# A change to a kernel

A Trainium2 kernel in raw Bass. Each change is traced through the code before it is run; then its result is given, and at the end why.

## The inputs

From the reference program:

~~~python
D_MODEL = 1024
BATCH = 1
SEQ = 256
DEPTH = 2
N_MIXERS = 3
N_HEADS = 8
HEAD_DIM = D_MODEL // N_HEADS
ROT_DIM = HEAD_DIM // 4
ROPE_THETA = 500000.0
MOBA_BLOCK = 256
MOBA_TOPK = 3
Q_CHUNK = 16
POOL_WINDOWS = (2, 4, 8, 16)
N_POOL_GROUPS = len(POOL_WINDOWS)
POOL_GROUP_DIM = D_MODEL // N_POOL_GROUPS
CONV_WIDTH = 3
D_FF = 4 * D_MODEL
NORM_EPS = 1e-6
NEG_INF = -1e30
CHUNK = 64
N_A_LAYERS = DEPTH // 2
N_B_LAYERS = DEPTH - N_A_LAYERS
MLA_HEADS = 8
Q_LORA = 384
KV_LORA = 256
NOPE_DIM = 128
ROPE_DIM = 64
V_DIM = 128
ROPE_THETA_2 = 10000.0
Q_BLOCK = 128
B_HEADS = 16
B_HEAD_DIM = 64
LEFT_CHUNKS = 8
BAND = (LEFT_CHUNKS + 1) * CHUNK
MAX_REL = 256
REL_TABLE = MAX_REL + CHUNK
D_FF_2 = -(-8 * D_MODEL // (3 * 256)) * 256
EPS = 1e-6
_drawn_inputs = setup_inputs
def setup_inputs(seed=0):
    out = dict(first_inputs(seed))
    for name, value in second_inputs(seed + 1).items():
        if name != "x":
            out[name + "_2"] = value
    return out
def setup_inputs(seed=0):
    import zlib
    import numpy as np
    out = dict(_drawn_inputs(seed))
    spreads = {}
    factors = {'norm_mix': 4.478, 'mla_g_q_2': 4.225, 'b_rel_table_2': 3.767}
    for name, (base, spread) in spreads.items():
        noise = np.random.default_rng([zlib.crc32(name.encode()), seed]).standard_normal(out[name].shape)
        drawn = base * np.exp(spread * noise) if base else spread * noise
        out[name] = __import__('jax').numpy.asarray(drawn.astype(out[name].dtype))
    for name, factor in factors.items():
        out[name] = (out[name] * factor).astype(out[name].dtype)
    return out
~~~

## The kernel

This version passes the check below. Parts that the changes do not touch are left out, as marked.

~~~python
from contextlib import ExitStack
import concourse.bass as bass
from concourse import mybir
F32 = mybir.dt.float32
F32R = mybir.dt.float32r
I32 = mybir.dt.int32
ALU = mybir.AluOpType
ACT = mybir.ActivationFunctionType
P = 128
T = 256
TT = T // P
D = 1024
KT = D // P
# ... lines 14 to 16 left out
SLOTS = 4
HALF = 512
FC = 256
EPS = 1e-6
# ... lines 21 to 35 left out
C_CHUNKED = C_CAUSAL + T
C_BAND = C_CHUNKED + T
# ... lines 38 to 41 left out
    def add(kind, n, width=W):
        first = len(CHUNKS)
# ... lines 44 to 46 left out
        first = len(CHUNKS)
# ... lines 48 to 54 left out
        first = len(CHUNKS)
# ... lines 56 to 61 left out
    at = {}
# ... lines 63 to 79 left out
AT = plan()
NCH = len(CHUNKS)
NM = DFF1 // FC
NF = DFF2 // FC
def place():
    ffn = {AT["ffn0"] + m for m in range(2, 3 * NF)} | {AT["ffn1"] + m for m in range(2, 3 * NF)}
    slot, prev, nth = [], [], []
    last = [-SLOTS + s for s in range(SLOTS)]
# ... lines 88 to 93 left out
        last[s] = c
# ... lines 95 to 97 left out
def due(cursor, w_o, h):
    return h >= 3 and PREV[cursor] < w_o + min(2, max(0, (h - 4) // 2))
# ... lines 100 to 103 left out
NORMS = ["mix0", "mlp0", "mix1", "mlp1", "final", "pre0", "lora", "post0", "fpre0", "fpost0",
         "kvsrc", "post1", "fpre1", "fpost1"]
NORM = {name: i for i, name in enumerate(NORMS)}
def two_blocks(nc, a, out):
    with ExitStack() as ctx:
        def sb(name, shape, dt=F32):
            return ctx.enter_context(nc.sbuf_tensor(name, shape, dt))
        def sem(name):
            return ctx.enter_context(nc.semaphore(name))
# ... lines 113 to 116 left out
        xs = sb("xs", [P, TT, D])
# ... lines 118 to 160 left out
        band = arena[:, 2048:2048 + 12 * P].rearrange("p (g n) -> p g n", n=3 * P)
# ... lines 162 to 167 left out
        chunked = const[:, C_CHUNKED:C_CHUNKED + T]
        inv = const[:, C_INV:C_INV + NA]
        const_band = const[:, C_BAND:C_BAND + 12 * P].rearrange("p (g n) -> p g n", n=3 * P)
        ps = ctx.enter_context(nc.psum_tensor("ps", [P, 8 * HALF], F32))
        def bank(b, lo=0, hi=HALF):
            return ps[:, b * HALF + lo:b * HALF + hi]
        w_loaded = [sem(f"w_loaded{s}") for s in range(SLOTS)]
        hi_ready = sem("hi_ready")
        lo_ready = sem("lo_ready")
        w_used = sem("w_used")
        row_loaded = [sem(f"row_loaded{s}") for s in range(ROW_SLOTS)]
        first_row_loaded = sem("first_row_loaded")
        first_half_loaded = sem("first_half_loaded")
# ... lines 181 to 199 left out
        x_ready = sem("x_ready")
        squares = sem("squares")
        var_ready = sem("var_ready")
        root_ready = sem("root_ready")
# ... lines 204 to 207 left out
        acc_part = sem("acc_part")
        pool_part = sem("pool_part")
        scale_ready = sem("scale_ready")
# ... lines 211 to 223 left out
        band_second = sem("band_scaled_second")
# ... lines 225 to 260 left out
        mlp = [Ffn("mlp0", AT["mlp0"]), Ffn("mlp1", AT["mlp1"])]
        ffn = [Ffn("ffn0", AT["ffn0"]), Ffn("ffn1", AT["ffn1"])]
        moba = Attn("moba", 8, 128.0 ** -0.5, 0)
        mla = Attn("mla", 8, 192.0 ** -0.5, 16)
        chk = Attn("chk", 16, 1.0, 32)
        mla.by_row = q_scale
# ... lines 267 to 274 left out
        ACC = {"wo": 0, "mlp0": 1, "mlp1": 2, "mwo": 3, "ffn0": 4, "bwo": 5, "ffn1": 6}
# ... lines 276 to 282 left out
        POSTS = {"post0": "fpre0", "fpost0": "kvsrc", "post1": "fpre1"}
# ... lines 284 to 356 left out
        def row(name, lo=0, hi=D):
            return rows[:, ROW[name] % ROW_SLOTS, lo:hi]
# ... lines 359 to 364 left out
        def _(sp):
# ... lines 366 to 370 left out
            def load_one(c):
                kind, i, width = CHUNKS[c]
                if kind in ("uq", "uqr"):
                    s, n = SLOT[c], QL // P
                    sp.wait_ge(lo_ready, PREV[c] + 1)
                    src = source(kind, i)
                    dst = raw[:, s, 0:width].rearrange("p (k h d) -> p k h d", k=n, d=src.shape[-1])
                    for k in range(n):
                        sp.dma_start(dst[:, k], src[:, k]).then_inc(w_loaded[s], 16)
                    return
                load(c, SLOT[c], source(kind, i), width, PREV[c] + 1 if PREV[c] >= 0 else None)
# ... lines 382 to 413 left out
            for layer in range(2):
                n0 = AT[f"ffn{layer}"]
                for m in range(4):
                    load_one(n0 + m)
                with sp.Fori(1, NF - 1) as i:
                    for j, src in enumerate((w_down2[layer, i - 1], w_gate2[layer, i + 1], w_up2[layer, i + 1])):
                        c = n0 + 4 + j
# ... lines 421 to 430 stand in the diff
                    sp.wait_ge(x_ready, 4 * 9 + 2 * t + h + 1)
                    cols = slice(h * HALF, (h + 1) * HALF)
                    sp.dma_start(out[0, t * P:(t + 1) * P, cols], x[:, t, cols]).then_inc(out_stored, 16)
            sp.wait_ge(out_stored, 16 * 2 * TT)
        BOTH = "both token tiles"
# ... lines 436 to 442 stand in the diff
            return squares_before(name) + (t + 1) * SUMS[name]
        @block.gpsimd
        def _(pool):
# ... lines 446 to 472 left out
            def premix_x(then):
                for t in range(TT):
                    nc.gpsimd.tensor_tensor(x_gained[then][:, t, :], x[:, t, :], row(then), ALU.mult)\
                        .then_inc(premixed, 1)
# ... lines 477 to 487 left out
            pool.wait_ge(ffn[0].lo_done, NF)
# ... lines 489 to 497 left out
        def split_stats(act, sum_squares, root, name, done, acc, quarters):
            for p in quarters:
                t, h = p // 2, p % 2
                act.wait_ge(*((acc_part, 3 * acc + p + 1) if p < 3 else (w_used, done)))
                if p >= 2:
                    act.wait_ge(squares, squares_before(name) + p - 1)
# ... lines 504 to 516 stand in the diff
            for b in range(2):
                act.wait_ge(heads_turned, 2 * i + b + 1)
                h = 4 * (n % 2) + 2 * b
                nc.scalar.activation(dst[:, h:h + 2, :].rearrange("p h t -> p (h t)"),
                                     bank(4 + 2 * (i % 2) + b), ACT.Copy).then_inc(heads_copied, 1)
# ... lines 522 to 526 left out
        def _(act):
            cursor = [0]
# ... lines 529 to 533 left out
            def hi_part(s, width, loaded, freed):
# ... lines 535 to 537 left out
                nc.scalar.activation(whi[:, s, 0:width], raw[:, s, 0:width], ACT.Copy).then_inc(hi_ready, 1)
# ... lines 539 to 541 left out
            half_done = [0]
            def hi_half():
                q = cursor[0]
                s, n = SLOT[q], half_done[0]
                if n == 0:
                    act.wait_ge(w_loaded[s], 16 * NTH[q])
                    act.wait_ge(w_used, PREV[q] + 1)
                ins = nc.scalar.activation(whi[:, s, n * D:(n + 1) * D], raw[:, s, n * D:(n + 1) * D], ACT.Copy)
                half_done[0] = 1 - n
                if n:
                    ins.then_inc(hi_ready, 1)
                    cursor[0] += 1
            def hi_next():
                if half_done[0]:
                    hi_half()
                    return
                q = cursor[0]
                if q == AT["pool"]:
                    act.wait_ge(pool_weighted, 1)
                hi_part(SLOT[q], CHUNKS[q][2], 16 * NTH[q], PREV[q] + 1 if PREV[q] >= 0 else None)
                cursor[0] += 1
            def sum_squares(name, t, src, width, col=0):
                nc.scalar.activation(junk[:, col * HALF:col * HALF + width], src, ACT.Square,
                                     accum_out=norm_stat(name, t, 0, col, col + 1)).then_inc(squares, 1)
            def root(name, t, width=1):
                count = 2 if t is BOTH else 1
                act.wait_ge(var_ready, 2 * NORM[name] + (2 if t is BOTH else t + 1))
                nc.scalar.activation(norm_stat(name, t, 2, 0, width), norm_stat(name, t, 1, 0, width),
                                     ACT.Sqrt).then_inc(root_ready, count)
            def stats(name, rooted=True):
                for t in range(TT):
                    act.wait_ge(x_ready, x_done(name, t))
# ... lines 574 to 584 left out
            def exponentials(at, h, buffer):
                act.wait_ge(at.maxed, h + 1)
                for t in range(TT):
                    lo, hi = (0, P) if t == 0 else (P, 3 * P)
                    c = at.col + 2 * h + t
                    nc.scalar.activation(probs[:, buffer, lo:hi], probs[:, buffer, lo:hi], ACT.Exp,
                                         bias=soft[:, 1, c:c + 1],
                                         scale=at.scale if at.by_row is None else at.by_row[:, 0, t:t + 1],
# ... lines 593 to 598 left out
            def copy_out(at, k):
                act.wait_ge(at.mixed, k + 1)
                nc.scalar.activation(act_hi[:, k, :], bank(7, 0, T), ACT.Copy).then_inc(at.o_hi, 1)
            def attention(at, w_o, fill):
                for h in range(at.heads + 3):
                    fill(h)
                    g = h - 2
                    if 0 <= g < at.heads:
                        copy_probs(at, g)
                    g = h - 3
                    if 0 <= g < at.heads:
# ... lines 610 to 616 stand in the diff
            def pair_step(at, j):
                for e in range(2):
                    if j:
# ... lines 620 to 626 stand in the diff
            def mlp_layer(f, layer):
                n0 = f.first
                def tail(i, first, last=False):
# ... lines 630 to 634 left out
                def copy_rest(value, b):
                    act.wait_ge(w_used, value)
                    nc.scalar.activation(by_token(up_sum), wide(b)[1], ACT.Copy).then_inc(f.rest_copied, 1)
# ... lines 638 to 658 left out
            def ffn_layer(f, name, post_name, done, acc):
                n0 = f.first
                def copy_rest(dst, value, b):
                    act.wait_ge(w_used, value)
                    nc.scalar.activation(by_token(dst), wide(b)[1], ACT.Copy).then_inc(f.rest_copied, 1)
# ... lines 664 to 668 left out
                def tail(i, first, last=False):
                    act.wait_ge(f.h_done, i + 1)
                    if not first and not last:
                        act.wait_ge(w_used, i * 3 + (n0 + 2))
                    nc.scalar.activation((last_hhi if last else hhi)[:, :, :].rearrange("p k t -> p (k t)"), hf, ACT.Copy)\
# ... lines 674 to 680 stand in the diff
                copy_turned(name, (2, 3))
# ... lines 682 to 706 left out
                cursor[0] = n0 + 31
# ... lines 708 to 713 stand in the diff
                preload(ACT.Sqrt)
                hi_before(n0 + 3 * (NF - 1))
            act.dma_start(rows[0:1, 0, :], row_source["mix0"].rearrange("a n -> a n")).then_inc(first_row_loaded, 16)
            def hi_part_of(c, h, landed, done):
                act.wait_ge(landed, 16)
                nc.scalar.activation(whi[:, SLOT[c], h * D:(h + 1) * D], raw[:, SLOT[c], h * D:(h + 1) * D],
                                     ACT.Copy).then_inc(done, 1)
# ... lines 721 to 758 left out
            for t in range(TT):
                for h in range(2):
                    p = 2 * t + h
                    act.wait_ge(x_ready, 4 * XR["mix1"] + p + 1)
                    if t:
                        act.wait_ge(squares, squares_before("mix1") + p - 1)
                    sum_squares("mix1", t, x[:, t, h * HALF:(h + 1) * HALF], HALF, h)
                root("mix1", t)
                if t == 0:
# ... lines 768 to 773 stand in the diff
            hi_before(AT["pool"])
            copy_turned("mlp1")
            stats("mlp1")
            mlp_layer(mlp[1], 1)
# ... lines 778 to 783 left out
            for t in range(TT):
                act.wait_ge(x_ready, x_done("pre0", t))
                act.wait_ge(squares, squares_after("pre0", t) - 1)
# ... lines 787 to 843 left out
            def last_heads(h):
# ... lines 845 to 873 left out
            for n in range(2):
# ... lines 875 to 879 left out
                nc.scalar.activation(V2[:, 0, n * HALF:(n + 1) * HALF], bank(2 * n), ACT.Copy,
                                     scale=norm_stat("kvsrc", 0, 6)).then_inc(vs_copied, 1)
            hi_before(AT["bq"] + 2)
            pair_step(chk, 0)
            hi_before(AT["bq"] + 3)
# ... lines 885 to 894 stand in the diff
            links = [0]
            def link(ins):
                links[0] += 1
                ins.then_inc(chain, 1)
                dve.wait_ge(chain, links[0])
            def lo_part(s, width, value):
                dve.wait_ge(hi_ready, value)
                nc.vector.tensor_tensor(wlo[:, s, 0:width], raw[:, s, 0:width], whi[:, s, 0:width].bitcast(F32),
                                        ALU.subtract).then_inc(lo_ready, 1)
            def lo_before(c):
                while cursor[0] < NCH and PREV[cursor[0]] < c:
                    lo_next()
            half_done = [0]
            def lo_half():
                q = cursor[0]
                s, n = SLOT[q], half_done[0]
                dve.wait_ge(hi_ready, q + 1)
                cols = slice(n * D, (n + 1) * D)
                ins = nc.vector.tensor_tensor(wlo[:, s, cols], raw[:, s, cols], whi[:, s, cols].bitcast(F32),
                                              ALU.subtract)
                half_done[0] = 1 - n
                if n:
                    ins.then_inc(lo_ready, 1)
                    cursor[0] += 1
            def lo_next():
                if half_done[0]:
                    lo_half()
                    return
                q = cursor[0]
                lo_part(SLOT[q], CHUNKS[q][2], q + 1)
                cursor[0] += 1
            def mean_square(name, t, widths=(D,), before=None):
                dve.wait_ge(squares, squares_after(name, 1 if t is BOTH else t))
                for tile in (range(TT) if t is BOTH and before else (t,)):
                    for i, w in enumerate(widths):
                        ins = nc.vector.tensor_scalar(norm_stat(name, tile, 1, i, i + 1),
                                                      norm_stat(name, tile, 0, i, i + 1),
                                                      norm_stat(before, tile, 4) if before else 1.0 / w, EPS,
                                                      ALU.mult, ALU.add)
                ins.then_inc(var_ready, 2 if t is BOTH else 1)
            def inverse_root(name, t, widths=(D,), mean=True, before=None):
                n = len(widths)
                def st(k, lo=0, hi=n):
                    return norm_stat(name, t, k, lo, hi)
# ... lines 939 to 982 left out
            def gained(name, p):
                h, t, cols = quarter(name, p)
                if p == 0:
                    wait_row(dve, name)
                level = TAKEN_AT.get(name, name)
                dve.wait_ge(x_ready, 4 * XR[level] + p + 1 if name in BY_QUARTERS + BY_TILES else x_done(name, t))
                nc.vector.tensor_tensor(xs[:, t, cols], x[:, t, cols], row(name)[:, cols], ALU.mult)\
                    .then_inc(xs_ready, 1)
                if p == 3:
                    dve.wait_ge(xs_ready, 4 * XSR[name] + 4)
                    if name not in TAKEN_AT:
                        release_row()
# ... lines 995 to 1003 left out
            def post_entry(name, before=None):
                then, start = POSTS[name], squares_before(name)
                def st(t, k, lo=0, hi=1):
                    return norm_stat(name, t, k, lo, hi)
                def factor(t):
                    return norm_stat(before, t, 4) if before else 1.0 / D
                def multiply(t, h):
                    cols = slice(h * HALF, (h + 1) * HALF)
                    nc.vector.tensor_tensor(y_turned[then][:, t, cols], bank(2 * t + h), both_rows[then][:, cols], ALU.mult)
# ... lines 1013 to 1022 left out
                def newton(t):
                    dve.wait_ge(root_ready, 2 * NORM[name] + t + 1)
                    link(nc.vector.reciprocal(st(t, 3), st(t, 2)))
                    link(nc.vector.scalar_tensor_tensor(out=st(t, 5), in0=st(t, 3), scalar=st(t, 1), in1=st(t, 3),
                                                        op0=ALU.mult, op1=ALU.mult))
                    link(nc.vector.tensor_scalar(st(t, 5), st(t, 5), -0.5, 1.5, ALU.mult, ALU.add))
                    if before:
                        link(nc.vector.scalar_tensor_tensor(out=st(t, 6), in0=st(t, 5),
                                                            scalar=norm_stat(before, t, 6), in1=st(t, 3),
                                                            op0=ALU.mult, op1=ALU.mult))
                    else:
                        link(nc.vector.tensor_tensor(st(t, 6), st(t, 5), st(t, 3), ALU.mult))
                def next_input(t, h):
                    cols = slice(h * HALF, (h + 1) * HALF)
                    nc.vector.scalar_tensor_tensor(out=xs[:, t, cols], in0=y_turned[then][:, t, cols], scalar=st(t, 6),
                                                   in1=x_gained[then][:, t, cols], op0=ALU.mult, op1=ALU.add)\
# ... lines 1039 to 1044 stand in the diff
                newton(0)
                next_input(0, 0)
# ... lines 1047 to 1057 left out
            def premix_x(name, t):
                then = POSTS[name]
                wait_row(dve, then)
                for h in range(2):
                    cols = slice(h * HALF, (h + 1) * HALF)
                    nc.vector.tensor_tensor(x_gained[then][:, t, cols], x[:, t, cols], row(then)[:, cols], ALU.mult)
            def premix_rows(name):
                then = POSTS[name]
                wait_row(dve, then)
                wait_row(dve, name)
                link(nc.vector.tensor_tensor(both_rows[then], row(name), row(then), ALU.mult))
            def update_x(name, t):
# ... lines 1070 to 1075 left out
                for h in range(2):
                    cols = slice(h * HALF, (h + 1) * HALF)
                    nc.vector.scalar_tensor_tensor(out=x[:, t, cols], in0=y_gained[:, t, cols],
                                                   scalar=norm_stat(name, t, 6), in1=x[:, t, cols],
# ... lines 1080 to 1098 stand in the diff
                    h, t, cols = quarter(name, p)
                    dve.wait_ge(*waits[p])
                    nc.vector.tensor_tensor(x[:, t, cols], x[:, t, cols], bank(2 * t + h), ALU.add)\
                        .then_inc(x_ready, 1)
# ... lines 1103 to 1143 left out
                ins.then_inc(at.normed, 1)
            def split_out(at, k):
# ... lines 1146 to 1152 stand in the diff
                        mask = masks(h)
                        dve.wait_ge(at.scored, h + 1)
                        maxima(at, h, mask, h % 3, 4 + h % 2)
                    g = h - 1
                    if 0 <= g < at.heads:
                        normalized(at, g, g % 3)
# ... lines 1159 to 1165 stand in the diff
                    mask = masks(2 * j + e)
                    dve.wait_ge(at.scored, j + 1)
# ... lines 1168 to 1177 left out
            def mlp_layer(f, between=None):
                n0, last = f.first, f is mlp[1]
                def square(i, b):
                    dve.wait_ge(f.rest_copied, i + 1)
                    nc.vector.tensor_tensor(by_token(up_sum), wide(b)[0], by_token(up_sum), ALU.add)\
                        .then_inc(f.summed, 1)
# ... lines 1184 to 1192 stand in the diff
                with dve.Fori(0, (NM - 2) // 2) as n:
                    for u in range(2):
# ... lines 1195 to 1205 left out
            def ffn_layer(f, name, post_name):
# ... lines 1207 to 1226 left out
                update_x(post_name, 0)
                sum_gate(0)
                update_x(post_name, 1)
# ... lines 1230 to 1238 stand in the diff
                scale_gate(1)
                lo_next()
# ... lines 1241 to 1253 left out
                cursor[0] = n0 + 31
                lo_next()
# ... lines 1256 to 1261 stand in the diff
                lo_before(n0 + 3 * (NF - 1))
            nc.vector.memset(scale_row[0:1, 0:P], 1.0).then_inc(ones_made, 1)
            def first_gained(p):
                h, t, cols = quarter("mix0", p)
                nc.vector.tensor_tensor(xs[:, t, cols], x[:, t, cols], bank(2 + h), ALU.mult).then_inc(xs_ready, 1)
            def lo_part_of(c, h, made, count, done):
                cols = slice(h * D, (h + 1) * D)
                dve.wait_ge(made, count)
                nc.vector.tensor_tensor(wlo[:, SLOT[c], cols], raw[:, SLOT[c], cols],
                                        whi[:, SLOT[c], cols].bitcast(F32), ALU.subtract).then_inc(done, 1)
            dve.wait_ge(first_row_spread, 1)
            dve.wait_ge(x_loaded, 16)
            dve.sem_inc(x_ready, 2)
# ... lines 1275 to 1315 left out
            def trig(table, lo, hi, heads):
                return table[:, :, lo:hi].unsqueeze(2).broadcast_to([P, TT, heads, hi - lo])
# ... lines 1318 to 1324 stand in the diff
                    .then_inc(qkv_v, 1)
# ... lines 1326 to 1353 left out
            def pool_entry():
                def st(t, k, lo=0, hi=1):
                    return norm_stat("mix1", t, k, lo, hi)
# ... lines 1357 to 1362 left out
                def variance(t):
# ... lines 1364 to 1367 left out
                    nc.vector.scalar_tensor_tensor(out=st(t, 1), in0=st(t, 0, 1, 2), scalar=1.0 / D,
                                                   in1=st(t, 1, 1, 2), op0=ALU.mult, op1=ALU.add)\
                        .then_inc(var_ready, 1)
                def newton(t):
                    dve.wait_ge(root_ready, 2 * NORM["mix1"] + t + 1)
                    link(nc.vector.reciprocal(st(t, 3), st(t, 2)))
                    link(nc.vector.scalar_tensor_tensor(out=st(t, 5), in0=st(t, 3), scalar=st(t, 1), in1=st(t, 3),
                                                        op0=ALU.mult, op1=ALU.mult))
                    link(nc.vector.tensor_scalar(st(t, 5), st(t, 5), -0.5, 1.5, ALU.mult, ALU.add))
                    return nc.vector.tensor_tensor(st(t, 6), st(t, 5), st(t, 3), ALU.mult)
# ... lines 1378 to 1382 left out
                newton(0).then_inc(scale_ready, 2)
                add(2)
# ... lines 1385 to 1395 stand in the diff
            for b in range(4):
                dve.wait_ge(act_hi_ready, 4 * ACTN["mix1"] + b + 1)
# ... lines 1398 to 1405 stand in the diff
                wait_row(dve, "pre0")
                link(nc.vector.tensor_tensor(row("pre0"), row("pre0"), row("final"), ALU.mult))
            mlp_layer(mlp[1], both_gains)
            for p in range(4):
                h, t, cols = quarter("pre0", p)
                dve.wait_ge(*((acc_part, 3 * ACC["mlp1"] + p + 1) if p < 3 else (w_used, mlp[1].first + 32)))
                nc.vector.scalar_tensor_tensor(out=x[:, t, cols], in0=bank(2 * t + h), scalar=norm_stat("mlp1", t, 4),
                                               in1=x[:, t, cols], op0=ALU.mult, op1=ALU.add).then_inc(x_ready, 1)
# ... lines 1414 to 1424 left out
                nc.vector.tensor_tensor(x[:, t, cols], x[:, t, cols], row("final")[:, cols], ALU.mult)\
                    .then_inc(x_ready, 1)
            inverse_root("final", BOTH, mean=False)
            link(nc.vector.tensor_tensor(norm_stat("final", BOTH, 4), norm_stat("final", BOTH, 6),
                                         norm_stat("final", BOTH, 6), ALU.mult))
            link(nc.vector.tensor_scalar(norm_stat("final", BOTH, 4), norm_stat("final", BOTH, 4), 1.0 / D, None,
                                         ALU.mult))
# ... lines 1432 to 1435 left out
                nc.vector.tensor_tensor(xs[:, t, 0:QL + KVL], lora_acc(t, 0, QL + KVL), row("lora", 0, QL + KVL),
                                        ALU.mult).then_inc(xs_ready, 1)
# ... lines 1438 to 1475 left out
                ins = nc.vector.tensor_scalar(stat[:, 1, 2 * NORM["lora"]:2 * NORM["lora"] + 2, n],
                                              stat[:, 0, 2 * NORM["lora"]:2 * NORM["lora"] + 2, n], 1.0 / width, None,
                                              ALU.mult)
            link(ins)
            for t in range(TT):
                ins = nc.vector.tensor_scalar(norm_stat("lora", t, 1, 0, 2), norm_stat("lora", t, 1, 0, 2),
                                              norm_stat("pre0", t, 4), EPS, ALU.mult, ALU.add)
# ... lines 1483 to 1491 left out
                ins = nc.vector.tensor_scalar(norm_stat("lora", t, 6, 0, 2), norm_stat("lora", t, 5, 0, 2),
                                              norm_stat("pre0", t, 6), None, ALU.mult)
# ... lines 1494 to 1497 left out
                nc.vector.tensor_scalar(xs[:, t, QL:k0], xs[:, t, QL:k0], norm_stat("lora", t, 6, 1, 2), None,
                                        ALU.mult)
# ... lines 1500 to 1514 left out
            nc.vector.tensor_scalar(q_scale[:, 0, :], norm_stat("lora", BOTH, 6), mla.scale, None, ALU.mult)
            link(nc.vector.tensor_scalar(q_scale[:, 1, :], norm_stat("lora", BOTH, 6), -mla.scale, None, ALU.mult))
# ... lines 1517 to 1525 left out
            def last_heads(h):
# ... lines 1527 to 1530 left out
                if h == 1:
                    premix_rows("post0")
                if h in (4, 5):
                    t = h - 4
# ... lines 1535 to 1545 stand in the diff
                dve.wait_ge(keys_rest, j + 1)
                nc.vector.tensor_tensor(kT[:, 2 * j:2 * j + 2, :], wide((GATE, UP)[j % 2])[0],
# ... lines 1548 to 1596 left out
            for j in range(2, KT + 2):
# ... lines 1598 to 1602 left out
                if j >= 4 and j < KT:
                    lo_half()
                if j < KT:
# ... lines 1606 to 1612 stand in the diff
                pe.wait_ge(lo_ready, value)
            def product(dst, left, right, start, stop, **kw):
                nc.tensor.matmul(dst, lhsT=left[0], rhs=right[0], start=start, stop=False, **kw)
                nc.tensor.matmul(dst, lhsT=left[0], rhs=right[1], start=False, stop=False, **kw)
                return nc.tensor.matmul(dst, lhsT=left[1], rhs=right[0], start=False, stop=stop, **kw)
            def slot(c):
                s = SLOT[c]
                return (whi[:, s, :], wlo[:, s, :])
            def cols(w, lo, hi):
                return (w[0][:, lo:hi], w[1][:, lo:hi])
            def acts(k, lo=0, hi=T):
                return (act_hi[:, k, lo:hi], act_lo[:, k, lo:hi])
            BUSY = {moba: (0, 0, 0, 0), mla: (0, 0, 0, 0)}
            def keep_busy(n, b):
                for _ in range(n):
                    nc.tensor.matmul(bank(b, 0, T), lhsT=ident, rhs=const[:, C_BAND:C_BAND + T],
                                     start=True, stop=True)
# ... lines 1630 to 1799 left out
            def attention(at, score, value, w_o, final, fill, name, before):
# ... lines 1801 to 1840 left out
            def pair_values(at, value, j):
# ... lines 1842 to 1844 left out
                for b in range(2):
                    for e in range(2):
                        o = ps[64 * e:64 * (e + 1), 7 * HALF + b * P:7 * HALF + T]
                        probs_in = probsT[:, e, 0:T] if b == 0 else probsT[:, e, T:3 * P]
                        ins = nc.tensor.matmul(o, lhsT=value(2 * j + e, b), rhs=probs_in,
# ... lines 1850 to 1866 stand in the diff
            def mlp_layer(f, norm, final, by_tokens=False):
                n0 = f.first
                def up(c, i, value, b, early=False):
# ... lines 1870 to 1872 left out
                    wide_out(slot(c), b).then_inc(w_used, 1)
                def down(c, i, value, first=False, last=False):
                    wait_chunk(value)
                    pe.wait_ge(f.lo_done, i + 1)
                    hi, lo = (last_hhi, last_hlo) if last else (hhi, hlo)
                    ins = rows_out(slot(c), 0, lambda k, t: (hi[:, k, t * P:(t + 1) * P], lo[:, k, t * P:(t + 1) * P]),
                                   first, last, final if last else None,
                                   turned_amid="pre0" if last and norm == "mlp1" else None)
                    if not last:
                        ins.then_inc(w_used, 1)
# ... lines 1883 to 1899 left out
            def ffn_layer(f, norm, then=None):
                n0 = f.first
                def gate_up(c, i, value, first=False, spread=False):
                    wait_chunk(value)
                    if first:
                        enter_by_tiles(norm, slot(c), GATE).then_inc(w_used, 1)
                    else:
                        pe.wait_ge(f.summed, i * 2 - 1)
                        wide_out(slot(c), GATE).then_inc(w_used, 1)
                    if spread:
                        spread_scales(norm)
                    wait_chunk(value + 1)
                    if not first:
                        pe.wait_ge(f.summed, i * 2)
                    wide_out(slot(c + 1), UP).then_inc(w_used, 1)
                def down(c, i, value, first=False, last=False):
                    wait_chunk(value)
                    pe.wait_ge(f.lo_done, i + 1)
                    hi, lo = (last_hhi, last_hlo) if last else (hhi, hlo)
                    ins = rows_out(slot(c), 0, lambda k, t: (hi[:, k, t * P:(t + 1) * P], lo[:, k, t * P:(t + 1) * P]),
                                   first, last, TILES if last else None)
                    if not last:
                        ins.then_inc(w_used, 1)
# ... lines 1923 to 1936 stand in the diff
                if c < 2:
# ... lines 1938 to 1961 left out
            def turn_heads(i):
# ... lines 1963 to 1968 left out
                for b in range(2):
                    for h in range(2):
                        for t in range(TT):
                            col = n * HALF + (2 * b + h) * HD1
# ... lines 1973 to 1993 left out
            attention(moba,
                      lambda h, t, o: nc.tensor.matmul(o, lhsT=qT[:, h, t * P:(t + 1) * P], rhs=kT[:, h, keys(t)],
                                                       start=True, stop=True),
# ... lines 1997 to 2003 stand in the diff
                pe.wait_ge(band_second if t else band_first, 1)
                for kk in range(KT):
# ... lines 2006 to 2012 left out
            for n, (h, t) in enumerate(TILES):
                for g in (2 * h, 2 * h + 1):
                    wait_acts("mix1", g + 1)
# ... lines 2016 to 2024 left out
            for n in range(4):
                half, t = n // 2, n % 2
# ... lines 2027 to 2195 left out
        band = np.where((s <= t) & (s > t - w), 1.0 / np.minimum(t + 1, w), 0.0) - (s == t)
        at = C_BAND + g * 3 * P
# ... lines 2198 to 2220 left out
~~~

## The check

Each version is built for the chip and then run in the instruction-level simulator with its race detector on. The run must end, and the outputs must be finite and agree with the reference within bounds. A version can fail by a data race, a semaphore race, a deadlock, NaN or inf, wrong values, a read of memory that it has not written, or a refusal by the build. The simulator fills memory that was never written with NaN and refuses most reads of bytes that still belong to an earlier tile. The race detector takes semaphore waits and drains, with what follows from them, as order. Queue order serves between TensorE's matmuls and transposes, except in the row-tile case below; on another engine it does not order a compute instruction's write after an earlier compute instruction's read, whatever the distance. It also counts as data races, when nothing orders them, two engines on one PSUM bank and 32-partition quadrant, reads included; two matmuls from different row tiles of one tiling mode into one bank and quadrant; and two Pool instructions in which different Q7 cores both read or both write the same 16 partitions, the cores being counted from each operand's start partition. A wait on an engine's compute instruction covers its earlier compute instructions. Most reads of SBUF or PSUM bytes last written under another tensor's name are refused, padding included.

## Change 1, to the kernel above

~~~diff
--- before.py
+++ after.py
@@ -421,10 +421,12 @@
                         sp.wait_ge(lo_ready, i * 3 + (c - 3 + 1 - 3))
                         sp.dma_start(raw[:, SLOT[c], :].rearrange("p (k f) -> p k f", f=src.shape[-1]), src)\
                           .then_inc(w_loaded[SLOT[c]], 16)
+                if layer == 0:
+                    load_one(AT["kvk"])
                 load_one(n0 + 31)
                 load_one(n0 + 32)
                 if layer == 0:
-                    for c in range(AT["kvk"], AT["ffn1"]):
+                    for c in range(AT["kvk"] + 1, AT["ffn1"]):
                         load_one(c)
             for t in range(TT):
                 for h in range(2):
@@ -436,7 +438,7 @@
         def norm_stat(name, t, what, lo=0, hi=1):
             n = 2 * NORM[name]
             return stat[:, what, n:n + 2, 0] if t is BOTH else stat[:, what, n + t, lo:hi]
-        SUMS = {name: 2 if name in ("lora", "mix1") or name in POSTS else 1 for name in NORMS}
+        SUMS = {name: 2 if name in ("lora", "mix1", "fpost1") or name in POSTS else 1 for name in NORMS}
         def squares_before(name):
             return sum(TT * SUMS[n] for n in NORMS[:NORM[name]])
         def squares_after(name, t):
@@ -504,13 +506,6 @@
                 sum_squares(name, t, bank(p), HALF, h)
                 if p == 1:
                     root(name, 0)
-        def post_stats(act, sum_squares, root, name, done, acc):
-            act.wait_ge(acc_part, 3 * acc + 2)
-            sum_squares(name, 0, ps[:, 0:D], D)
-            root(name, 0)
-            act.wait_ge(w_used, done)
-            sum_squares(name, 1, ps[:, D:2 * D], D)
-            root(name, 1)
         def copy_heads(act, i):
             n = QKV_ORDER[i]
             dst = qT if n < 2 else kT
@@ -610,7 +605,7 @@
                         copy_out(at, g)
                     if h < at.heads:
                         exponentials(at, h, h % 3)
-                    if h == at.heads - 1:
+                    if h == at.heads + 1:
                         preload(ACT.Sqrt)
                     if due(cursor[0], w_o, h):
                         hi_next()
@@ -620,7 +615,7 @@
                         copy_probs(at, 2 * (j - 1) + e)
                     if j < KT:
                         exponentials(at, 2 * j + e, 2 * (j % 2) + e)
-                if j == KT - 1:
+                if j == KT:
                     preload(ACT.Sqrt)
                 if j:
                     copy_out(at, j - 1)
@@ -674,7 +669,10 @@
                         .then_inc(f.hi_done, 1)
                 def part(c, n):
                     hi_part(SLOT[c], W, n * 16 + 16 * (NTH[c] - 1), n * 3 + (c - 2 - 3))
-                split_stats(act, sum_squares, root, post_name, done, acc, (0, 1, 2))
+                split_stats(act, sum_squares, root, post_name, done, acc, (0, 1))
+                if half_done[0]:
+                    hi_half()
+                split_stats(act, sum_squares, root, post_name, done, acc, (2,))
                 copy_turned(name, (0, 1))
                 split_stats(act, sum_squares, root, post_name, done, acc, (3,))
                 root(post_name, 1)
@@ -708,6 +706,8 @@
                 hi_next()
                 hi_next()
                 copy_rest(gate, n0 + 3 * (NF - 1), GATE)
+                if f is ffn[0]:
+                    hi_next()
                 head(NF - 1, False)
                 copy_rest(up_sum, n0 + 3 * (NF - 1) + 1, UP)
                 tail(NF - 1, False, True)
@@ -768,6 +768,9 @@
                     act.wait_ge(scale_ready, 4)
                     nc.scalar.activation(band[:, :, 0:T], const_band[:, :, 0:T], ACT.Copy,
                                          scale=norm_stat("mix1", 0, 6)).then_inc(band_first, 1)
+            act.wait_ge(scale_ready, 6)
+            nc.scalar.activation(band[:, :, T:3 * P], const_band[:, :, T:3 * P], ACT.Copy,
+                                 scale=norm_stat("mix1", 1, 6)).then_inc(band_second, 1)
             for b in range(4):
                 act.wait_ge(pooled, b + 1)
                 nc.scalar.activation(act_hi[:, 2 * b:2 * b + 2, :], by_token(bank(4 + b)), ACT.Copy).then_inc(act_hi_ready, 1)
@@ -885,10 +888,11 @@
             pair_step(chk, 1)
             for j in range(2, KT + 1):
                 pair_step(chk, j)
-                if j < KT - 2:
+                if j < KT - 2 or j == KT:
                     hi_half()
             ffn_layer(ffn[1], "fpre1", "post1", AT["bwo"] + 4, ACC["bwo"])
-            post_stats(act, sum_squares, root, "fpost1", ffn[1].first + 33, ACC["ffn1"])
+            split_stats(act, sum_squares, root, "fpost1", ffn[1].first + 33, ACC["ffn1"], range(4))
+            root("fpost1", 1)
         @block.vector
         def _(dve):
             cursor = [0]
@@ -1039,6 +1043,8 @@
                         .then_inc(xs_ready, 1)
                 if then == "kvsrc":
                     dve.wait_ge(premixed, 3)
+                if then == "fpre1":
+                    lo_half()
                 first_half(0)
                 second_half(0)
                 multiply(0, 1)
@@ -1080,19 +1086,35 @@
                                                    op0=ALU.mult, op1=ALU.add).then_inc(x_ready, 1)
                 if t == TT - 1:
                     dve.sem_inc(row_used, 2)
-            def post(name, before=None, then=None):
+            def last_post(name, before):
+                start = squares_before(name)
+                def st(t, k, lo=0, hi=1):
+                    return norm_stat(name, t, k, lo, hi)
+                def multiply(t, h):
+                    cols = slice(h * HALF, (h + 1) * HALF)
+                    nc.vector.tensor_tensor(xs[:, t, cols], bank(2 * t + h), row(name)[:, cols], ALU.mult)
                 wait_row(dve, name)
                 for t in range(TT):
-                    mean_square(name, t, before=before)
-                    nc.vector.tensor_tensor(xs[:, t, :], ps[:, t * D:(t + 1) * D], row(name), ALU.mult)
-                    inverse_root(name, t, mean=False, before=before)
+                    dve.wait_ge(squares, start + 2 * t + 1)
+                    link(nc.vector.tensor_scalar(st(t, 1, 1, 2), st(t, 0, 0, 1), norm_stat(before, t, 4), EPS,
+                                                 ALU.mult, ALU.add))
+                    multiply(t, 0)
+                    dve.wait_ge(squares, start + 2 * t + 2)
+                    nc.vector.scalar_tensor_tensor(out=st(t, 1), in0=st(t, 0, 1, 2), scalar=norm_stat(before, t, 4),
+                                                   in1=st(t, 1, 1, 2), op0=ALU.mult, op1=ALU.add)\
+                        .then_inc(var_ready, 1)
+                    multiply(t, 1)
+                    dve.wait_ge(root_ready, 2 * NORM[name] + t + 1)
+                    link(nc.vector.reciprocal(st(t, 3), st(t, 2)))
+                    link(nc.vector.scalar_tensor_tensor(out=st(t, 5), in0=st(t, 3), scalar=st(t, 1), in1=st(t, 3),
+                                                        op0=ALU.mult, op1=ALU.mult))
+                    link(nc.vector.tensor_scalar(st(t, 5), st(t, 5), -0.5, 1.5, ALU.mult, ALU.add))
+                    link(nc.vector.scalar_tensor_tensor(out=st(t, 6), in0=st(t, 5), scalar=norm_stat(before, t, 6),
+                                                        in1=st(t, 3), op0=ALU.mult, op1=ALU.mult))
                     for h in range(2):
                         cols = slice(h * HALF, (h + 1) * HALF)
-                        nc.vector.scalar_tensor_tensor(out=x[:, t, cols], in0=xs[:, t, cols],
-                                                       scalar=norm_stat(name, t, 6), in1=x[:, t, cols],
-                                                       op0=ALU.mult, op1=ALU.add).then_inc(x_ready, 1)
-                        if then:
-                            gained(then, 2 * t + h)
+                        nc.vector.scalar_tensor_tensor(out=x[:, t, cols], in0=xs[:, t, cols], scalar=st(t, 6),
+                                                       in1=x[:, t, cols], op0=ALU.mult, op1=ALU.add).then_inc(x_ready, 1)
                 release_row()
             def sum_entry(name, waits, between=None):
                 def add(p):
@@ -1146,7 +1168,7 @@
                 dve.wait_ge(at.o_hi, k + 1)
                 nc.vector.tensor_tensor(act_lo[:, k, :], bank(7, 0, T), act_hi[:, k, :].bitcast(F32),
                                         ALU.subtract).then_inc(at.o_lo, 1)
-            def attention(at, masks, w_o, fill):
+            def attention(at, masks, w_o, fill, converted=99):
                 for h in range(at.heads + 4):
                     fill(h)
                     if h < at.heads:
@@ -1159,7 +1181,7 @@
                     g = h - 3
                     if 0 <= g < at.heads:
                         split_out(at, g)
-                    if h and due(cursor[0], w_o, h - 1):
+                    if 0 < h < converted and due(cursor[0], w_o, h - 1):
                         lo_next()
             def pair_maxima(at, j, masks):
                 for e in range(2):
@@ -1184,9 +1206,11 @@
                     dve.wait_ge(f.summed, i + 1)
                     nc.vector.scalar_tensor_tensor(out=hf, in0=up_sum, scalar=0.0, in1=up_sum, op0=ALU.max,
                                                    op1=ALU.mult).then_inc(f.h_done, 1)
-                while cursor[0] < n0 + 3:
+                while cursor[0] < n0 + 2:
                     lo_next()
+                lo_half()
                 square(0, GATE)
+                lo_half()
                 hidden_lo(f, 0)
                 lo_before(n0)
                 extra = cursor[0] - (n0 + 3)
@@ -1230,9 +1254,9 @@
                 lo_before(n0 + 1)
                 diagonals(name)
                 sum_up(0)
-                lo_next()
                 copy_scales(name)
                 scale_gate(0)
+                lo_next()
                 gated(0, True)
                 hidden_lo(f, 0)
                 sum_gate(1)
@@ -1256,6 +1280,8 @@
                 lo_next()
                 sum_gate(NF - 1)
                 scale_gate(NF - 1)
+                if f is ffn[0]:
+                    lo_half()
                 sum_up(NF - 1)
                 gated(NF - 1)
                 hidden_lo(f, NF - 1, True)
@@ -1318,7 +1344,8 @@
             dve.wait_ge(trig_ready, 2)
             def copy_qkv(i):
                 n = QKV_ORDER[i]
-                lo_before(2 * i + 1)
+                if i < 5:
+                    lo_before(2 * i + 1)
                 dve.wait_ge(w_used, 2 * i + 2)
                 dst = qk_tok[:, 1, n * HALF:(n + 1) * HALF] if n < 4 else V[:, 1, (n - 4) * HALF:(n - 3) * HALF]
                 nc.vector.tensor_scalar(dst, bank(2 * (i % 2) + 1), norm_stat("mix0", 1, 6), None, ALU.mult)\
@@ -1385,11 +1412,9 @@
                 add(3)
                 gained("mix1", 2)
                 variance(1)
+                newton(1).then_inc(scale_ready, 2)
                 gained("mix1", 3)
                 release_row()
-                link(newton(1))
-                nc.vector.tensor_scalar(band[:, :, T:3 * P], const_band[:, :, T:3 * P], st(1, 6), None, ALU.mult)\
-                    .then_inc(band_second, 1)
             mlp_layer(mlp[0], scale_pool_weights)
             pool_entry()
             lo_half()
@@ -1398,8 +1423,8 @@
                 nc.vector.tensor_tensor(act_lo[:, 2 * b:2 * b + 2, :], by_token(bank(4 + b)),
                                         act_hi[:, 2 * b:2 * b + 2, :].bitcast(F32), ALU.subtract).then_inc(act_lo_ready, 1)
             lo_half()
-            sum_entry("mlp1", [(pool_part, p + 1) for p in range(3)] + [(w_used, AT["pool"] + 1)],
-                      lambda: lo_before(mlp[0].first + 31))
+            sum_entry("mlp1", [(pool_part, p + 1) for p in range(3)] + [(w_used, AT["pool"] + 1)])
+            lo_before(mlp[0].first + 31)
             late_roots("mlp1", square=True)
             def both_gains():
                 wait_row(dve, "final")
@@ -1535,11 +1560,10 @@
                     link(nc.vector.tensor_scalar(x[:, t, :], x[:, t, :], norm_stat("final", t, 6), None, ALU.mult))
                 if h == 6:
                     premix_x("post0", 0)
-                if h == mla.heads + 2:
-                    premix_x("post0", 1)
-            attention(mla, lambda h: (chunked[:, P:T], chunked), AT["mwo"], last_heads)
+            attention(mla, lambda h: (chunked[:, P:T], chunked), AT["mwo"], last_heads, mla.heads + 1)
+            premix_x("post0", 1)
+            post_entry("post0")
             lo_before(AT["mwo"] + 2)
-            post_entry("post0")
             ffn_layer(ffn[0], "fpre0", "post0")
             post_entry("fpost0", "fpre0")
             def sum_keys(j):
@@ -1606,7 +1630,7 @@
                     pair_normalized(chk, j)
             post_entry("post1")
             ffn_layer(ffn[1], "fpre1", "post1")
-            post("fpost1", "fpre1")
+            last_post("fpost1", "fpre1")
         @block.tensor
         def _(pe):
             def wait_chunk(value):
@@ -1850,17 +1874,26 @@
                                                start=b == 0, stop=b == 1)
                 ins.then_inc(at.mixed, 1)
             def pairs_from(at, first, score, value, w_o, final, name, before):
+                def second_half_out(k, half):
+                    col = (k % 2) * D + half * HALF
+                    ins = product(bank(2 + half), acts(k, P, T), cols(slot(w_o + k // 2), col, col + HALF),
+                                  start=k == 0, stop=False, skip_group_check=True)
+                    if k % 2 and half:
+                        ins.then_inc(w_used, 1)
                 for j in range(first, KT + 1):
                     k = j - 2
                     turn_pair(at, j - 1, 0)
                     if 0 < k < KT - 2:
-                        head_out(w_o, k - 1, final, (1,))
+                        second_half_out(k - 1, 0)
+                        if k < KT - 3:
+                            second_half_out(k - 1, 1)
                     turn_pair(at, j - 1, 1)
                     pe.wait_ge(at.o_lo, k + 1)
                     head_out(w_o, k, final, (0,))
                     pair_values(at, value, j - 1)
                     if j + 1 < KT:
                         pair_scores(at, score, j + 1)
+                second_half_out(KT - 4, 1)
                 pe.wait_ge(at.o_lo, KT)
                 head_out(w_o, KT - 1, final, (0,))
                 second_rows(w_o, KT - 3, name, before)
@@ -1923,14 +1956,11 @@
                 gate_up(n0, 0, n0 + 1, True)
                 gate_up(n0 + 2, 1, n0 + 3, spread=True)
                 down(n0 + 4, 0, n0 + 5, first=True)
-                with pe.Fori(2, NF - 1 if then else NF) as i:
+                with pe.Fori(2, NF - 1) as i:
                     gate_up(n0 + 5, i, i * 3 + (n0 + 6 - 6))
                     down(n0 + 7, i - 1, i * 3 + (n0 + 8 - 6))
-                if then:
-                    gate_up(n0 + 29, NF - 1, n0 + 30)
-                    last_downs(f, n0 + 31, n0 + 32, NF, then, (5, 6))
-                else:
-                    down(n0 + 32, NF - 1, n0 + 33, last=True)
+                gate_up(n0 + 29, NF - 1, n0 + 30)
+                last_downs(f, n0 + 31, n0 + 32, NF, then, (5, 6) if then else ())
             turn("mix0", parts=(0, 1, 2))
             def qkv_products(i, kh):
                 c = 2 * i + kh
@@ -1997,7 +2027,6 @@
                       lambda h, k: V[:, k, h * HD1:(h + 1) * HD1], AT["wo"], TILES, last_values, "mlp0", (2, 4))
             mlp_layer(mlp[0], "mlp0", TILES, True)
             pe.wait_ge(masks_loaded, 16)
-            keep_busy(5, 7)
             for t in range(TT):
                 lo, hi = ((0, T), (T, 3 * P))[t]
                 pe.wait_ge(xs_ready, 4 * XSR["mix1"] + 2 * t + 2)
~~~

### Trace

1. The hunks, in order.
- SP: `load_one(AT["kvk"])` moves ahead of `n0 + 31`, `n0 + 32` for layer 0.
- `SUMS`: fpost1 takes 2 sums.
- `post_stats` is removed.
- Both Sqrt preloads move later.
- ACT ffn_layer: `split_stats` is cut in two, with `hi_half()` between if a half is open.
- ACT, ffn[0]: an extra `hi_next()`.
- ACT: takes over `band[:, :, T:3 * P]` after `scale_ready` 6.
- ACT chk: an extra `hi_half()` at j == KT; fpost1 by quarters.
- DVE post_entry: `lo_half()` for fpre1.
- DVE: `last_post` replaces `post`.
- DVE attention: a `converted` limit.
- DVE mlp_layer: halves around `square(0)`.
- DVE ffn_layer: `lo_next` moves and an extra `lo_half` appears.
- DVE: `copy_qkv`, `pool_entry`, the mlp1 entry and the post0 order change.
- PE: `second_half_out`, the ffn1 tail through `last_downs`, and `keep_busy` removed.

2. Does the early kvk load block SP? NF = 2816/256 = 11, so ffn0 has chunks n0..n0+32. In the loop c = n0+4 waits lo_ready = 3 + c - 5 = n0+2, so the previous user is c-3 = n0+1. Three slots rotate from there, leaving one slot free. kvk is the next chunk and most likely takes that slot, so its wait is old by then. `place()` is left out. The new range starts at `AT["kvk"] + 1`, so nothing is loaded twice.

3. Conversions of kvk. ACT sets cursor n0+31, converts 31 and 32, then kvk as the third. hi_ready becomes kvk+1. DVE does 31 and 32, then `lo_half()` waits `hi_ready, q + 1`. ACT's third conversion follows `copy_rest(gate, n0 + 30)`, which needs PE gate 10. DVE reaches the half after `sum_gate(NF - 1)`, which needs that same copy. Up to that conversion ACT waits on nothing that DVE makes after its half. The later `lo_before(n0 + 30)` starts with `if half_done[0]`, so the second half follows. There is no cycle.

4. band_second. ACT waits `scale_ready, 6`. band_first waits for 4 after `newton(0).then_inc(scale_ready, 2)`, so 2 came earlier, and `newton(1).then_inc(scale_ready, 2)` gives 6. newton(1) waits on root_ready from `root("mix1", 1)`, which ACT issues in the t loop before the new wait. Each operand that newton(1) itself writes and reads back is guarded by a `link`, and the increment is on its last instruction. PE still waits `band_second if t`. Later users of scale_ready, if any, are left out.

5. Is the ACT write legal? SBUF to SBUF, with a [P,1] scale at fp32, has the same form as band_first. Columns T:3P are disjoint from 0:T.

6. ffn1 tail on PE. `Fori(2, 10)` gives i = 2..9: first trip gate_up 2 and down 1, last trip gate_up 9 and down 8. Then gate_up(n0+29, 10, n0+30), and the downs n0+31 and n0+32 go to `last_downs`. That covers 33 chunks. ACT waits acc_part 3*6+p+1 = 19, 20, 21, then w_used first+33. `last_downs` is left out; ffn0 already uses it, but whether it accepts `then` None cannot be seen.

7. Squares for fpost1. `squares_before` counts only earlier names and fpost1 is the last norm, so no other base moves. ACT makes 4 increments; DVE waits start+1..start+4. For p = 2 ACT waits squares start+1, and for p = 3 start+2. These are met by p = 0 and p = 1.

8. `last_post`. Column 1 of st 1 is written and linked. The scalar_tensor_tensor after `multiply(t, 0)` writes st(t, 1) from st(t, 0, 1, 2) and increments var_ready; ACT root then reads it. DVE waits root_ready before `reciprocal`. Do the `multiply` writes to xs reach their readers in order? They precede the links, and a wait on a link covers earlier DVE instructions. Bank reads of `multiply(t, 0)` against ACT's Square on the same bank follow the squares wait. At t = 1, ACT's reads are of banks 2 and 3, and DVE reads each of them only after its squares wait. The old xs readers on PE ended long before the last accumulation.

9. chk halves. ACT after `hi_before(AT["bq"] + 3)` with previous user c-4 stands at bwo+3, if bq and bwo adjoin. The halves at j = 2..5 finish bwo+3 and ffn1's n0. The half at j = 8 opens n0+1 and needs w_used bwo+2. `second_half_out` increments at k-1 = 1 and 3, so bwo+2 comes at j = 6. This is met.

10. Can the new DVE `lo_half()` in post_entry deadlock? It stands before `first_half(0)`. ACT closes n0+1 only after `split_stats(..., (0, 1))`, whose `root(name, 0)` waits var_ready from DVE's later second_half(0). If DVE's cursor were n0+1, hi_ready n0+2 would never come. If it is n0 or lower, hi_ready was met at ACT j = 5. DVE does four halves at j = 4..7; its starting cursor, and the tail of post_entry, lie in lines left out. A start at bwo+2 gives n0 here and no cycle; a start at bwo+3 gives the cycle. The printed lines do not decide this.

11. `second_half_out`. k = 1..5 issues heads 0..4 for half 0 and 0..3 for half 1, then (4, 1) after the loop. `second_rows` starts at KT-3 = 5, so no head is missed. acts(k, P, T) into banks 2 and 3 has start only at k = 0. Head 4's operands were waited for at o_lo 5 or more.

12. converted = 9 allows h = 4..8 at DVE, at most five conversions, with limit mwo+1 at h-1 = 7. From mwo+1 that gives mwo+1..mwo+3 and n0. The rest, `lo_before(AT["mwo"] + 2)`, follows post_entry, and PE needs n0+1 only after the entry. `premix_x("post0", 1)` runs before post_entry, and next_input comes after several links.

13. mlp_layer. `while cursor[0] < n0 + 2`, then two halves, reaches n0+3 as before. `square(0, GATE)` needs chunk n0 and its copy, which do not need n0+2. copy_qkv at i = 5 skips a conversion that a later lo_next takes up. The chunk n0 conversions move behind `sum_entry` for mlp1 only, and PE's product there needs pool chunks already converted. `keep_busy(5, 7)` carried no wait or increment.

14. Weighing. No printed line gives a certain failure. The riskiest place is step 10, a hang if DVE stands one chunk further on; next are `last_downs` with None and unseen scale_ready counts. The riskiest new access whose order is shown is ACT's band write, closed by `act.wait_ge(scale_ready, 6)`. The forecast is a pass, with a deadlock as the chief alternative.

Verdict before the run: it passes the check (chance of passing: 60 in 100).

### Result

The version deadlocked.

~~~text
DeadlockException: Deadlock detected!
simulate(): machine quiescent with 41 timeline(s) still parked — deadlock:
  core 0 I-1342: parked on SemWait { wait: SyncWait { sync_type: semaphore, id: 140, ant_name: Some("var_ready"), wait_mode: sem_ge_imm, wait_value: Some(23), wait_reg: None }, receive_overhead_ns: 8 }
  core 0 I-2826: parked on SemWait { wait: SyncWait { sync_type: semaphore, id: 104, ant_name: Some("hi_ready"), wait_mode: sem_ge_imm, wait_value: Some(145), wait_reg: None }, receive_overhead_ns: 7 }
[cut]
~~~

## Trying a fix

Step 10 found this cycle. `var_ready` 23 is 2*11+0+1, ACT's `root("post1", 0)`; `hi_ready` 145 is DVE's new `lo_half()`, likely on ffn1's second chunk. The half must follow the variance but may precede `newton(0)`, so ACT's half stays between its Squares.

~~~diff
--- before.py
+++ after.py
@@ -1044,9 +1044,9 @@
                 if then == "kvsrc":
                     dve.wait_ge(premixed, 3)
-                if then == "fpre1":
-                    lo_half()
                 first_half(0)
                 second_half(0)
                 multiply(0, 1)
+                if then == "fpre1":
+                    lo_half()
                 newton(0)
                 next_input(0, 0)
~~~

DVE's variance now precedes the `hi_ready` wait; ACT then roots and closes its open half without needing anything further from DVE. `lo_before(n0 + 1)` closes DVE's half at the latest. Conversion counts stay unchanged. The remaining risk is a later fault hidden by the hang: the left-out part of `ffn_layer` with ACT's cursor one chunk further on, `last_downs` with None, or `last_post`. A pass is likelier than not. Chance of passing: 83 in 100.

The patched version passed the check.

The run confirms that moving the half past `second_half(0)` ends the hang and that no other fault shows; the patched version was not run on a chip. The cycle is cured. The try's "must follow the variance" holds only while the half waits `hi_ready, q + 1` and ScalarE closes its half after `root(name, 0)`: a wait that covers ScalarE's first half alone would do too. Given up is only that half's place ahead of `first_half(0)`. Other hunks were not tested alone.

## Why change 1 failed

In `hi_half`, only the second half increments `hi_ready`, yet `lo_half` waits for `q + 1` even when it reads the first half alone. A wait on that count is safe only if nothing that ScalarE awaits before its second half comes later on VectorE. Before the change, no printed line put a conversion ahead of the variance in `post_entry`. The rule comes from the code; the Trainium skill's page on debugging hangs lists unsatisfiable semaphore waits as a cause, so a chip would hang too (not run).

The trace in hindsight. Step 10 found the cycle, then left it open: "The printed lines do not decide this." The printed halves pointed to the start at bwo+3. ScalarE's four, `j` = 2 to 5, finish two chunks by step 9's own count, and VectorE's four, `j` = 4 to 7, look like their partners two trips later. The change then opens one more half on each side, at `j == KT` and in `post_entry`, which suggests the same third chunk. The start itself is not printed, so this was strong evidence rather than proof. Step 14 should have ranked the deadlock above a pass.

Step 13 speaks of "chunk n0 conversions" behind `sum_entry`. The moved call is `lo_before(mlp[0].first + 31)`, which converts every remaining chunk whose previous slot user lies below that number. Neither run shows a fault there.

To carry over. When a change pairs half-chunk conversions across two engines, check which increment the consumer's half waits on. If only the producer's second half increments, check that nothing the producer awaits before it comes after the consumer's wait.
